# A change to a kernel

A Trainium2 kernel in Tile. Each change is traced through the code before it is run; then its result is given, and at the end why.

## The inputs

From the reference program:

~~~python
D_MODEL = 1024
BATCH = 1
SEQ = 2048
DEPTH = 1
PLE_DIM = 256
MIX_WIDTH = D_MODEL
NORM_EPS = 1e-6
D_FF = 4 * D_MODEL
GLA_WIDTH = MIX_WIDTH // 2
GLA_HEADS = 4
GLA_DV = GLA_WIDTH // GLA_HEADS
GLA_DK = GLA_DV // 2
GLA_KEY_WIDTH = GLA_HEADS * GLA_DK
GLA_GATE_RANK = 16
GLA_GATE_NORMALIZER = 16.0
GLA_CONV = 4
GLA_CHUNK = 64
GLA_COLS = 2 * GLA_KEY_WIDTH + 2 * GLA_WIDTH + GLA_GATE_RANK
GLA_SPLITS = (GLA_KEY_WIDTH, 2 * GLA_KEY_WIDTH, 2 * GLA_KEY_WIDTH + GLA_WIDTH, 2 * GLA_KEY_WIDTH + 2 * GLA_WIDTH)
RWKV_WIDTH = MIX_WIDTH - GLA_WIDTH
RWKV_HEAD = 64
RWKV_HEADS = RWKV_WIDTH // RWKV_HEAD
RWKV_DECAY_RANK = 32
RWKV_AAA_RANK = 32
RWKV_GATE_RANK = 96
RWKV_GN_EPS = 64e-5
RWKV_COLS = 3 * RWKV_WIDTH + RWKV_DECAY_RANK + RWKV_AAA_RANK + RWKV_GATE_RANK
RWKV_SPLITS = (RWKV_WIDTH, 2 * RWKV_WIDTH, 3 * RWKV_WIDTH, 3 * RWKV_WIDTH + RWKV_DECAY_RANK, 3 * RWKV_WIDTH + RWKV_DECAY_RANK + RWKV_AAA_RANK)
D_IN = GLA_COLS + RWKV_COLS
~~~

The reference program's inputs, by name, type and shape:

~~~text
x: float32 [1, 2048, 1024]
p: float32 [1, 1, 2048, 256]
ln_mix: float32 [1, 1024]
w_in: float32 [1, 1024, 3248]
gla_conv_w: float32 [1, 4, 1024]
gla_gk_w: float32 [1, 16, 256]
gla_gk_b: float32 [1, 256]
gla_norm_g: float32 [1, 128]
rwkv_mu: float32 [1, 1696]
rwkv_w0: float32 [1, 512]
rwkv_w2: float32 [1, 32, 512]
rwkv_a0: float32 [1, 512]
rwkv_a2: float32 [1, 32, 512]
rwkv_g2: float32 [1, 96, 512]
rwkv_k_k: float32 [1, 512]
rwkv_k_a: float32 [1, 512]
rwkv_r_k: float32 [1, 8, 64]
rwkv_gn_w: float32 [1, 512]
rwkv_gn_b: float32 [1, 512]
w_out: float32 [1, 1024, 1024]
ln_mlp: float32 [1, 1024]
w_ff1: float32 [1, 1024, 4096]
w_ff2: float32 [1, 4096, 1024]
ln_ple: float32 [1, 1024]
w_ple_gate: float32 [1, 1024, 1024]
w_ple_proj: float32 [1, 256, 1024]
ln_final: float32 [1024]
~~~

## The kernel

This version passes the check below. Parts that the changes do not touch are left out, as marked.

~~~python
from contextlib import ExitStack
import concourse.bass as bass
import concourse.tile as tile
from concourse import mybir
from concourse._compat import with_exitstack
from concourse.masks import make_identity
F32 = mybir.dt.float32
F32R = mybir.dt.float32r
I32 = mybir.dt.int32
U32 = mybir.dt.uint32
AF = mybir.ActivationFunctionType
ALU = mybir.AluOpType
AX = mybir.AxisListType
PSUM = bass.MemoryType.PSUM
P = 128
S = 2048
D = 1024
KT = 8
TB = 512
NB = S // TB
FF = 4096
FG = 8
AHEAD = 1
FETCH = 4
QF = 14
QS = 0.7
ZF = 5
ZS = 0.5
MF = 10
MS = 1
TAIL = 2
R_STEPS = 26
G_STEPS = 9
EPS = 1e-6
GN_EPS = 64e-5
DECAY = 0.6065306597126334
RSQRT_MAGIC = 0x5F3759DF
VEC_COLS = {}
# ... lines 39 to 46 left out
NV = _n
GLA_Q, GLA_K, GLA_V, GLA_G = 0, 2, 4, 8
RW_R, RW_K, RW_V = 12, 16, 20
NZ = 24
@with_exitstack
def tile_hybrid_block(ctx: ExitStack, tc: tile.TileContext, a: dict, out: bass.AP):
    nc = tc.nc
    V, A, G, T = nc.vector, nc.scalar, nc.gpsimd, nc.tensor
    const = ctx.enter_context(tc.tile_pool(name="const", bufs=1))
    sb = ctx.enter_context(tc.tile_pool(name="sb", bufs=1))
    ps = ctx.enter_context(tc.tile_pool(name="ps", bufs=1, space=PSUM))
    counter = [0]
    stage = ["c"]
    def st(shape, tag, bufs, dtype=F32):
        counter[0] += 1
        return sb.tile(shape, dtype, tag=tag, bufs=bufs, name=f"{stage[0]}.{tag}_{counter[0]}")
    def pt(tag, bufs, n=512):
        counter[0] += 1
        t = ps.tile([P, 512], F32, tag=tag, bufs=bufs, name=f"{stage[0]}.{tag}_{counter[0]}")
        return t[:, :n] if n < 512 else t
    def g2(n=TB):
        return st([P, 520], "g2", 10)[:, :n]
    def ht(n=TB, dtype=F32):
        return st([P, 520], "h", 8, dtype)[:, :n]
    def cx(n=TB, dtype=F32):
        return st([P, 520], "x", 32, dtype)[:, :n]
    def gx(n=512):
        return pt("gx", 4, n)
    def ct(shape, name, dtype=F32):
        return const.tile(shape, dtype, tag=name, name=name)
    def ld(dst, src):
        nc.sync.dma_start(dst, src)
    vec = ct([P, NV], "vec")
    ld(vec, a["vec"])
    def vc(name, i=0):
        lo, _ = VEC_COLS[name]
        return vec[:, lo + i : lo + i + 1]
    def vr(name):
        lo, hi = VEC_COLS[name]
        return vec[:, lo:hi]
    ident = ct([P, P], "ident")
    make_identity(nc, ident)
# ... lines 89 to 105 left out
    for half in range(2):
        for q in range(4):
            m = mask[64 * half : 64 * half + 64, 64 * q : 64 * q + 64]
            G.affine_select(
                out=m, in_=m, pattern=[[1, 64]], base=0 if q in (0, 3) else -1,
                channel_multiplier=-1, compare_op=ALU.is_ge, fill=0.0,
            )
    LEVELS = (16, 8, 4, 2, 1)
    lmask = {}
    def level_mask(s):
        def f():
            m = g2(64)
            G.memset(m, 1.0)
            G.affine_select(
                out=m, in_=m, pattern=[[-2 * s, 64 // s], [0, s]], base=0,
                channel_multiplier=1, compare_op=ALU.is_ge, fill=0.0,
            )
            G.affine_select(
                out=m, in_=m, pattern=[[2 * s, 64 // s], [0, s]], base=s - 1,
                channel_multiplier=-1, compare_op=ALU.is_ge, fill=0.0,
            )
            lmask[s] = ct([P, 64], f"lm{s}", U32)
            V.tensor_copy(lmask[s], m)
        return f
    convh = ct([P, 32], "convh")
    V.tensor_scalar(convh, vr("conv"), 0.5, None, ALU.mult)
    omu = ct([P, 14], "omu")
    V.tensor_scalar(omu, vr("mu"), -1.0, 1.0, ALU.mult, ALU.add)
    w0h = ct([P, 4], "w0h")
    V.tensor_scalar(w0h, vr("w0"), 0.5, None, ALU.mult)
    a0h = ct([P, 4], "a0h")
    V.tensor_scalar(a0h, vr("a0"), 0.5, None, ALU.mult)
    kah = ct([P, 4], "kah")
    V.tensor_scalar(kah, vr("k_a"), 0.5, None, ALU.mult)
    ka1 = ct([P, 4], "ka1")
    V.tensor_scalar(ka1, vr("k_a"), -0.5, 1.0, ALU.mult, ALU.add)
    ngh = ct([P, 1], "ngh")
    V.tensor_scalar(ngh, vr("norm_g"), 0.5, None, ALU.mult)
    w2s = cx(TB, F32R)[:96]
    a2s = cx(TB, F32R)[:96]
    gks = cx(256, F32R)[:96]
    g2h = cx(TB, F32R)[:96]
    g2l = cx(TB, F32R)[:96]
    def low_rank():
        for dst, key in ((w2s, "rwkv_w2"), (a2s, "rwkv_a2")):
            raw = g2()[:96]
            for q in range(3):
                ld(raw[32 * q : 32 * q + 32], a[key])
            V.tensor_copy(dst, raw)
            V.tensor_tensor(out=dst[64:96], in0=raw[64:96], in1=dst[64:96], op=ALU.subtract)
        raw = g2()[:96]
        G.memset(raw, 0.0)
        for q in range(3):
            ld(raw[32 * q : 32 * q + 16, :256], a["gla_gk_w"])
        V.tensor_copy(gks, raw[:, :256])
        V.tensor_tensor(out=gks[64:96], in0=raw[64:96, :256], in1=gks[64:96], op=ALU.subtract)
        raw = g2()[:96]
        ld(raw, a["rwkv_g2"])
        V.tensor_copy(g2h, raw)
        V.tensor_tensor(out=g2l, in0=raw, in1=g2h, op=ALU.subtract)
    gst = ct([P, 4, P], "gst")
    G.memset(gst, 0.0)
    qzero = [ct([P, 2, 2, 64], f"qz{x}") for x in range(2)]
    for t in qzero:
        G.memset(t, 0.0)
    rst = ct([P, 4, 64], "rst")
    G.memset(rst, 0.0)
    def dram(name, shape):
        return [tc.dram_tile(shape, F32, name=f"{name}{b}") for b in range(NB)]
    d_ar, d_bk = dram("d_ar", [P, 4, 2 * TB]), dram("d_bk", [P, 4, 2 * TB])
    d_v, d_bv, d_g = (dram(n, [P, 4, TB]) for n in ("d_v", "d_bv", "d_g"))
    d_gq, d_gk, d_gb = (dram(n, [P, 2, TB]) for n in ("d_gq", "d_gk", "d_gb"))
    d_gv, d_gg = (dram(n, [P, 4, TB]) for n in ("d_gv", "d_gg"))
    d_o = dram("d_o", [P, KT, TB])
    def rsqrt(v, n, tag):
        half = st([P, n], tag + "i", 1, I32)
        V.tensor_scalar(half, v.bitcast(I32), 1, None, ALU.logical_shift_right)
        yi = st([P, n], tag + "y", 2, I32)
        V.tensor_scalar(yi, half, -1, RSQRT_MAGIC, ALU.mult, ALU.add)
        y = yi.bitcast(F32)
        t = st([P, n], tag + "t", 1)
        for _ in range(3):
            V.tensor_tensor(out=t, in0=y, in1=y, op=ALU.mult)
            V.scalar_tensor_tensor(t, t, -0.5, v, ALU.mult, ALU.mult)
            V.scalar_tensor_tensor(y, t, 1.5, y, ALU.add, ALU.mult)
        return y
    wcount = [0]
    loaded = []
    def take_w():
        return loaded.pop(0)
    def load_w(src):
        raw = st([P, 1024], "wr", 3)
        ld(raw, src)
        parts = []
        for x in range(2):
            r = raw[:, 512 * x : 512 * x + 512]
            hi, lo = st([P, 512], "wh", 5, F32R), st([P, 512], "wl", 5, F32R)
            A.copy(hi, r)
            eng = G if wcount[0] % 2 and stage[0][0] == "z" else V
            wcount[0] += 1
            eng.tensor_tensor(out=lo, in0=r, in1=hi, op=ALU.subtract)
            parts.append((hi, lo))
        return parts
    def xt():
        return cx(TB, F32R)
    def split_x(x, gain=None, hi=None):
        hi, lo = hi or xt(), xt()
        if gain is None:
            A.copy(hi, x)
            V.tensor_tensor(out=lo, in0=x, in1=hi, op=ALU.subtract)
        else:
            A.activation(hi, x, AF.Copy, scale=gain)
            V.scalar_tensor_tensor(lo, x, gain, hi, ALU.mult, ALU.subtract)
        return hi, lo
    def mm3(acc, w, i, xs, start, stop, m=P):
        off = (i % 4) * P
        wh, wl = (t[:, off : off + m] for t in w[i // 4])
        T.matmul(acc, wh, xs[0], start=start, stop=False)
        T.matmul(acc, wh, xs[1], start=False, stop=False)
        T.matmul(acc, wl, xs[0], start=False, stop=stop)
    def thin(acc, w, x):
        for m in (0, 64):
            T.matmul(acc[m : m + 64], w[:, m : m + 64], x, start=True, stop=True)
    def panel(w, xs, m=P):
        acc = pt("mm", 4)
        for k in range(KT):
            mm3(acc[:m], w, k, xs[k], k == 0, k == KT - 1, m)
            if k == KT // 2 - 1:
                tick()
        return acc
    class Norm:
        def __init__(self):
            self.acc = None
            self.n = 0
        def add(self, h):
            if self.acc is None:
                self.acc = st([P, TB], "nacc", 2)
                A.activation(self.acc, h, AF.Square)
            else:
                sq = g2()
                A.activation(sq, h, AF.Square)
                V.tensor_tensor(out=self.acc, in0=self.acc, in1=sq, op=ALU.add)
            self.n += 1
        def rstd(self):
            self.sums()
            return self.spread()
        def sums(self):
            c = gx(4)
            for t in range(4):
                thin(c[:, t : t + 1], self.acc[:, t * P : t * P + P], ones1)
            v = st([P, 4], "nv", 2)
            V.tensor_scalar(v, c, 1.0 / D, EPS, ALU.mult, ALU.add)
            self.y = rsqrt(v, 4, "nr")
        def spread(self):
            y = self.y
            b = gx()
            for t in range(4):
                T.transpose(b[:, t * P : t * P + P], y[:, t : t + 1].to_broadcast([P, P]), ident)
            bs = st([P, TB], "nb", 2)
            A.copy(bs, b)
            return bs
    lastc = {}
    early = {}
    pcs = {}
    def z_units(b):
        units = []
        z = {}
        def fetch(k):
            while z["got"] < min(k + FETCH, KT if b == 0 else 2 * KT):
                x = g2()
                ld(x, a["xT"][b, :, z["got"] % KT, :])
                z["x"].append(x)
                z["got"] += 1
            return z["x"][k]
        def square(k):
            return lambda: z["n"].add(fetch(k))
        def rstd():
            z["n"].sums()
            pcs[b] = st([P, 4, 8], "pc", 4)
        def spread():
            z["bs"] = z["n"].spread()
        def operand(k):
            def f():
                if b == 0:
                    z["xs"].append(split_x(fetch(k), vc("ln_mix", k), hi()))
                else:
                    x = fetch(KT + k)
                    V.scalar_tensor_tensor(x, x, vc("ln_mix", k), z["bs"], ALU.mult, ALU.mult)
                    z["xs"].append(split_x(x, hi=hi()))
            return f
        z.update(n=Norm(), xs=[], x=[], got=0)
        hi = lambda: ht(TB, F32R) if b % 2 == 0 else None
        squares, operands = [square(k) for k in range(KT)], [operand(k) for k in range(KT)]
        early[b] = named(f"z{b}", operands) if b == 0 else (
            named(f"z{b}", squares + [rstd]), named(f"z{b}", [spread] + operands))
        def project(m=P):
            return panel(take_w(), z["xs"], m)
        def scaled(out, acc, m=P):
            if b == 0:
                V.tensor_tensor(out=out, in0=acc[:m], in1=z["bs"][:m], op=ALU.mult)
            else:
                A.copy(out, acc[:m])
        def normed(acc, m=P):
            if b > 0:
                return acc
            y = g2()
            scaled(y[:m], acc, m)
            return y
        def shift(y, m, mi):
            t = g2()
            A.activation(t[:m], y[:m], AF.Copy, scale=omu[:m, mi : mi + 1])
            mu = vc("mu", mi)[:m]
            V.scalar_tensor_tensor(t[:m, 1:], y[:m, 0 : TB - 1], mu, t[:m, 1:], ALU.mult, ALU.add)
            prev = lastc.get(("r", mi))
            if prev is not None:
                V.scalar_tensor_tensor(t[:m, 0:1], prev[:m], mu, t[:m, 0:1], ALU.mult, ALU.add)
            last = st([P, 1], f"lr{mi}", 2)
            A.copy(last[:m], y[:m, TB - 1 : TB])
            lastc[("r", mi)] = last
            return t
        def low_a():
# ... lines 327 to 331 left out
            def post():
# ... lines 333 to 362 left out
                for i in range(2):
                    V.tensor_tensor(out=xx[i], in0=xx[i], in1=ab[i], op=ALU.subtract)
                    for c in range(TB // P):
                        cs = slice(c * P, c * P + P)
                        V.tensor_tensor_scan(ab[i][:, cs], ones, xx[i][:, cs], 0.0, ALU.mult, ALU.add)
                    nc.sync.dma_start(d_gb[b][:, i], ab[i])
            return post
        def low_b():
            acc = project(96)
            def post():
# ... lines 373 to 378 left out
                for p in range(4):
# ... lines 380 to 385 left out
                    A.copy(g, pg)
                    nc.sync.dma_start(d_g[b][:, p], g)
            return post
        c8 = lambda t: t.rearrange("p (c t) -> p c t", t=64)
        m4 = lambda t: t.rearrange("p (m c t) -> p m c t", c=2, t=64)
        def rw_k(p):
            def f():
                k = shift(normed(project()), P, RW_K - RW_R + p)
                cols = slice(p * P, p * P + P)
                kq = g2()
                A.activation(kq, k, AF.Square, scale=vc("k_k", p))
                def post():
                    sp = gx(8)
                    for t in range(4):
                        thin(sp[:, 2 * t : 2 * t + 2], kq[:, t * P : t * P + P], bo2)
                    v = st([P, 8], "rnv", 1)
                    V.tensor_scalar(v, sp, 1e-24, None, ALU.max)
                    iv = rsqrt(v, 8, "rr")
                    ib = g2()
                    V.tensor_copy(ib.rearrange("p (t e) -> p t e", e=64), iv.unsqueeze(2).to_broadcast([P, 8, 64]))
                    pa = gx()
                    T.matmul(pa, a2s[:, cols], z["as"], start=True, stop=True)
                    an = g2()
                    A.activation(an, pa, AF.Tanh, bias=a0h[:, p : p + 1], scale=0.5)
                    kf = g2()
                    A.activation(kf, an, AF.Identity, bias=ka1[:, p : p + 1], scale=kah[:, p : p + 1])
                    A.activation(an, an, AF.Copy, bias=-0.5, scale=-0.5)
                    V.tensor_tensor(out=kf, in0=kf, in1=k, op=ALU.mult)
                    yield
                    ivb = gx()
                    for t in range(4):
                        T.transpose(ivb[:, t * P : t * P + P], ib[:, t * P : t * P + P], ident)
                    kkn = g2()
                    V.scalar_tensor_tensor(kkn, k, vc("k_k", p), ivb, ALU.mult, ALU.mult)
                    V.tensor_tensor(out=an, in0=an, in1=kkn, op=ALU.mult)
                    z["kkn"], z["an"], z["kf"] = kkn, an, kf
                return post
            return f
        def rw_r(p):
            def f():
                r = shift(normed(project()), P, p)
                cols = slice(p * P, p * P + P)
                def post():
                    pw = gx()
                    T.matmul(pw, w2s[:, cols], z["ws"], start=True, stop=True)
                    cs = g2()
                    A.activation(cs, pw, AF.Tanh, bias=w0h[:, p : p + 1], scale=0.5)
                    A.activation(cs, cs, AF.Copy, bias=0.5, scale=0.5)
                    V.tensor_tensor_scan(cs, rst64, cs, 0.0, ALU.mult, ALU.add)
                    ep = cx(520).rearrange("p (c t) -> p c t", t=65)
                    G.memset(ep[:, :, 0:1], 1.0)
                    A.activation(ep[:, :, 1:65], c8(cs), AF.Exp, scale=-DECAY)
                    A.activation(cs, cs, AF.Exp, scale=DECAY)
                    G.tensor_copy(pcs[b][:, p, :], ep[:, :, 64])
                    e4 = ep.rearrange("p (m c) t -> p m c t", c=2)
                    for x in range(2):
                        ms, cc = slice(2 * x, 2 * x + 2), slice(4 * x, 4 * x + 4)
                        ds_ = slice(TB * x, TB * x + TB)
                        ar, bk = g2(), g2()
                        av = ar.rearrange("p (m n) -> p m n", m=2)
                        V.tensor_tensor(
                            out=av[:, :, 64:192].rearrange("p m (c t) -> p m c t", c=2),
                            in0=m4(z["kkn"])[:, ms], in1=e4[:, ms, :, 0:64], op=ALU.mult)
                        V.tensor_tensor(
                            out=av.rearrange("p m (q t) -> p m q t", q=4)[:, :, 0:4:3, :],
                            in0=m4(r)[:, ms], in1=e4[:, ms, :, 1:65], op=ALU.mult)
                        nc.sync.dma_start(d_ar[b][:, p, ds_], ar)
                        bv = bk.rearrange("p (c n) -> p c n", n=P)
                        V.tensor_tensor(out=bv[:, :, 0:64], in0=c8(z["an"])[:, cc], in1=c8(cs)[:, cc], op=ALU.mult)
                        V.tensor_tensor(out=bv[:, :, 64:128], in0=c8(z["kf"])[:, cc], in1=c8(cs)[:, cc], op=ALU.mult)
                        nc.sync.dma_start(d_bk[b][:, p, ds_], bk)
                    V.scalar_tensor_tensor(r, r, vc("r_k", p), z["kf"], ALU.mult, ALU.mult)
                    z["rk"] = r
                return post
            return f
        def rw_v(p):
            def f():
                v = shift(normed(project()), P, RW_V - RW_R + p)
                def post():
                    nc.sync.dma_start(d_v[b][:, p], v)
                    pb = gx()
                    T.matmul(pb, bones, z["rk"], start=True, stop=True)
                    bv = g2()
                    V.tensor_tensor(out=bv, in0=v, in1=pb, op=ALU.mult)
                    nc.sync.dma_start(d_bv[b][:, p], bv)
                return post
            return f
        def conv(i):
            def f():
                acc = project()
                x = cx(TB + 3)
                prev = lastc.get(("c", i))
                if prev is None:
                    G.memset(x[:, 0:3], 0.0)
                else:
                    G.tensor_copy(x[:, 0:3], prev)
                scaled(x[:, 3:], acc)
                last = st([P, 3], f"lc{i}", 2)
                G.tensor_copy(last, x[:, TB : TB + 3])
                lastc[("c", i)] = last
                o = g2()
                A.activation(o, x[:, 3:], AF.Copy, scale=convh[:, 4 * i + 3 : 4 * i + 4])
                for j in range(3):
                    V.scalar_tensor_tensor(o, x[:, j : j + TB], convh[:, 4 * i + j : 4 * i + j + 1], o, ALU.mult, ALU.add)
                th = g2()
                A.activation(th, o, AF.Tanh)
                V.scalar_tensor_tensor(th, th, 1.0, o, ALU.add, ALU.mult)
                dst = d_gq[b][:, i] if i < GLA_K else d_gk[b][:, i - GLA_K] if i < GLA_V else d_gv[b][:, i - GLA_V]
                nc.sync.dma_start(dst, th)
            return f
        def gate(i):
            def f():
                y, th = normed(project()), g2()
                A.activation(th, y, AF.Tanh, scale=0.5)
                V.scalar_tensor_tensor(th, th, 1.0, y, ALU.add, ALU.mult)
                nc.sync.dma_start(d_gg[b][:, i - GLA_G], th)
            return f
        wz = a["w_z"]
        units += [(low_a, wz[NZ]), (low_b, wz[NZ + 1])]
        for p in range(4):
            units += [(rw_k(p), wz[RW_K + p]), (rw_r(p), wz[RW_R + p]), (rw_v(p), wz[RW_V + p])]
        units += [(conv(i), wz[i]) for i in range(GLA_G)]
        units += [(gate(i), wz[i]) for i in range(GLA_G, RW_R)]
        return named(f"z{b}", units)
    def gla_units(b, j):
        js = slice(j * P, j * P + P)
        u = []
        s_ = {}
        def load():
            q, k, bb = (st([P, 2, P], n, 1) for n in ("gq", "gk", "gb"))
            ld(q, d_gq[b][:, :, js])
            ld(k, d_gk[b][:, :, js])
            ld(bb, d_gb[b][:, :, js])
            v = st([P, 4, P], "gv", 1)
            ld(v, d_gv[b][:, :, js])
            s_.update(q=q, k=k, b=bb)
            dp = gx(4)
            qk = st([P, 2, P], "gqk", 3)
            V.tensor_tensor(out=qk, in0=q, in1=k, op=ALU.mult)
            for i in range(2):
                thin(dp[:, 2 * i : 2 * i + 2], qk[:, i], bo2)
            ds = st([P, 4], "gds", 1)
            V.tensor_copy(ds, dp)
            S_ = st([P, 4, P], "gS", 1)
            V.tensor_tensor(
                out=S_, in0=ident.unsqueeze(1).to_broadcast([P, 4, P]),
                in1=ds.unsqueeze(2).to_broadcast([P, 4, P]), op=ALU.mult,
            )
            s_["S"] = S_
            bank = gx()
            for h in range(4):
                T.transpose(bank[:, h * P : h * P + P], v[:, h], ident)
            vt = st([P, 4, P], "gvt", 1)
            A.copy(vt.rearrange("p h e -> p (h e)"), bank)
            s_["vt"] = vt
        u.append(load)
        def level(levels):
            def f():
                bank = gx(256 * len(levels))
                for x, s in enumerate(levels):
                    k, q = decayed(s, fine=True)
                    for i in range(2):
                        c0 = x * 256 + i * P
                        T.matmul(bank[:, c0 : c0 + P], k[:, i], q[:, i].rearrange("p e t -> p (e t)"), start=True, stop=True)
                for x, s in enumerate(levels):
                    n = P // (2 * s)
                    V.copy_predicated(
                        s_["S"].rearrange("p g (n h s) -> p g n h s", h=2, s=s)[:, :, :, 1, :],
                        lmask[s].rearrange("p (n s) -> p n s", s=s).unsqueeze(1).to_broadcast([P, 4, n, s]),
                        bank[:, x * 256 : x * 256 + 256].rearrange("p (g n s) -> p g n s", g=4, s=s),
                    )
            return f
        def decayed(s, fine=False):
            n = P // (2 * s)
            lv = lambda t: t.rearrange("p i (n h s) -> p i n h s", h=2, s=s)
            bb, kv, qv = lv(s_["b"]), lv(s_["k"]), lv(s_["q"])
            ref = bb[:, :, :, 0, s - 1 : s].to_broadcast([P, 2, n, s])
            e = st([P, 2, P], "ge", 2)
            ev = lv(e)
            V.tensor_tensor(out=ev[:, :, :, 0], in0=ref, in1=bb[:, :, :, 0], op=ALU.subtract)
            V.tensor_tensor(out=ev[:, :, :, 1], in0=bb[:, :, :, 1], in1=ref, op=ALU.subtract)
            A.activation(e, e, AF.Exp, scale=1.0 / 16.0)
            qk = st([P, 2, P], "gqk", 3)
            if fine:
                V.tensor_tensor(out=qk, in0=s_["k"], in1=e, op=ALU.mult)
                qz = qzero[LEVELS.index(s) % 2]
                for e_ in range(2):
                    er = slice(64 * e_, 64 * e_ + 64)
                    V.tensor_tensor(
                        out=qz[er, :, e_].rearrange("p i (n s) -> p i n s", s=s), in0=qv[er, :, :, 1], in1=ev[er, :, :, 1],
                        op=ALU.mult)
                return qk, qz
            V.tensor_tensor(out=lv(qk)[:, :, :, 0], in0=kv[:, :, :, 0], in1=ev[:, :, :, 0], op=ALU.mult)
            V.tensor_tensor(out=lv(qk)[:, :, :, 1], in0=qv[:, :, :, 1], in1=ev[:, :, :, 1], op=ALU.mult)
            return qk
        def coarse():
            banks = (gx(256), gx(256))
            S_ = s_["S"].rearrange("p (i e) t -> p e i t", e=2)
            for x, s in enumerate((64, 32)):
                qk = decayed(s)
                for h in range(4):
                    i, e_ = divmod(h, 2)
                    qc = qk[64 * e_ : 64 * e_ + 64, i]
# ... lines 589 to 593 left out
                for e_ in range(2):
                    for j0 in range(0, P, 2 * s):
                        A.copy(
                            S_[j0 : j0 + s, e_, :, j0 + s : j0 + 2 * s],
                            banks[e_][j0 : j0 + s, x * P : x * P + 2 * s].rearrange("p (i t) -> p i t", i=2))
        u.append(coarse)
        for s in range(0, len(LEVELS), 2):
            u.append(level(LEVELS[s : s + 2]))
        def chunk():
            bb, vt = s_["b"], s_["vt"]
# ... lines 604 to 638 left out
            s_["o"] = o
        u.append(chunk)
        def finish():
            o = s_["o"]
# ... lines 643 to 654 left out
            sg = st([P, 4, P], "gvt", 1)
            ld(sg, d_gg[b][:, :, js])
            V.scalar_tensor_tensor(
                sg.rearrange("p h e -> p (h e)"), bank, ngh, sg.rearrange("p h e -> p (h e)"), ALU.mult, ALU.mult)
            nc.sync.dma_start(d_o[b][:, 0:4, js], sg)
        u.append(finish)
        return u
    NJ = S // P
    dlt = [tc.dram_tile([32, 32, 32], F32, name=f"dlt{x}") for x in range(NJ)]
    dtt = [tc.dram_tile([32, 32, 32], F32, name=f"dtt{x}") for x in range(NJ)]
    dtp = [tc.dram_tile([16, 32, 32], F32, name=f"dtp{x}") for x in range(NJ)]
    TT = ct([P, 8, 64], "TT")
    G.memset(TT, 0.0)
    lo, hi = slice(0, 64), slice(64, 128)
    halves = (lo, hi)
    def rwkv_units(b, j):
        js = slice(j * P, j * P + P)
# ... lines 672 to 674 left out
        def load():
            js2 = slice(j * 256, j * 256 + 256)
            we, wo, bk = (st([P, 4, 2, P], n, 1) for n in ("rwe", "rwo", "rbk"))
            f3 = lambda t: t.rearrange("z p c n -> z p (c n)")
            ld(f3(bk)[lo], d_bk[b][lo, :, js2])
            for x in range(2):
                for p in range(4):
                    ld(bk[hi, p, :, 64 * x : 64 * x + 64],
                       d_bk[b][hi, p, js2].rearrange("z (c n) -> z c n", n=P)[:, :, 64 - 64 * x : 128 - 64 * x])
            ld(f3(we)[lo], d_ar[b][lo, :, js2])
            ld(f3(wo)[hi], d_ar[b][hi, :, js2])
            v = st([P, 4, P], "rv", 1)
            ld(v, d_v[b][:, :, js])
            s_.update(we=we, wo=wo, bk=bk, v=v)
            s_["gb"] = st([P, 4, 2, P], "rgb", 1)
            s_["pe"] = st([P, 2, 4, 64], "rpe", 1)
            s_["po"] = st([P, 2, 4, 64], "rpo", 1)
        u.append(load)
        def gram(pp):
            def f():
# ... lines 695 to 712 left out
        def solve():
            gbv = s_["gb"].rearrange("z p c n -> z p (c n)")
            dl = dlt[job].rearrange("(k e p c) s t -> k e s p c t", k=2, e=2, p=4)
            for e in range(2):
                for k in range(2):
                    rows = slice(64 * e + 32 * k, 64 * e + 32 * k + 32)
                    for c in range(2):
                        co = 64 + 64 * c + 32 * k
                        nc.sync.dma_start(dl[k, e, :, :, c, :], gbv[rows, :, co : co + 32])
            lt = st([P, 32, 32], "rlt", 1)
            for r in range(4):
                ld(lt[32 * r : 32 * r + 32], dlt[job])
            s_["lt"] = lt
        def trans():
# ... lines 727 to 740 left out
            for c in range(2):
                A.copy(s_["pe"][hi, c], tv[halves[c], 0])
                V.tensor_copy(s_["po"][lo, c], tv[halves[c], 1])
        def rows(t0, t1):
            def f():
# ... lines 746 to 755 left out
                for t in range(t0, t1):
                    n, k = t // 4 + 1, slice(0 if t < 16 else 16, t + 1)
                    pr = st([P, 8, 32], "rpr", 1)
                    V.tensor_tensor(
# ... lines 760 to 771 left out
        def place():
# ... lines 773 to 775 left out
            for r in range(4):
                nc.sync.dma_start(dtt[job][:, r : r + 29 : 4, :], tt[32 * r : 32 * r + 32])
                nc.sync.dma_start(dtp[job][:, :, 8 * r : 8 * r + 8], tp[32 * r : 32 * r + 16])
            T11 = st([P, 4, 2, 32], "rT11", 1)
            dv = dtt[job].rearrange("(k e p q) s t -> k q e s p t", k=2, e=2, p=4)
            TTv = TT.rearrange("z (p e) t -> z e p t", e=2)
            for q in range(2):
                for k in range(2):
                    r0 = 64 * (1 - q) + 32 * k
                    for e in range(2):
                        ld(TTv[r0 : r0 + 32, e, :, 32 * k : 32 * k + 32], dv[k, q, e])
            dp = dtp[job].rearrange("(e p c) s t -> e s p c t", e=2, p=4)
            for e in range(2):
                ld(T11[64 * e : 64 * e + 32].rearrange("z p c t -> z (p c) t"), dp[e].rearrange("s p c t -> s (p c) t"))
            s_["T11"] = T11
        def join():
            T11 = s_["T11"]
            gbv = s_["gb"].rearrange("z p c n -> z p (c n)")
            w1s = st([P, 8, 32], "rwt", 1)
            for e in range(2):
                w1 = gx(P)
                ar = slice(64 * e, 64 * e + 32)
                for p in range(4):
                    for q in range(2):
                        r1 = 64 * (1 - q) + 32
                        co = 64 + 64 * q + 32
                        T.matmul(w1[r1 : r1 + 32, p * 32 : p * 32 + 32], gbv[ar, p, co : co + 32], T11[ar, p, q], start=True, stop=True)
                for r1 in (32, 96):
                    A.copy(
                        w1s[r1 : r1 + 32].rearrange("z (p e) (i r) -> z e p i r", e=2, r=4)[:, e],
                        w1[r1 : r1 + 32].rearrange("z (p r i) -> z p i r", p=4, r=4))
            yield
            w2 = gx(256)
            for h in range(8):
                for q in range(2):
                    r0 = 64 * (1 - q)
                    r1 = r0 + 32
                    hs = slice(h * 32, h * 32 + 32)
                    T.matmul(w2[r0 : r0 + 32, hs], w1s[r1 : r1 + 32, h], TT[r1 : r1 + 32, h, 32:64], start=True, stop=True)
            for q in range(2):
                r0 = 64 * (1 - q)
                A.copy(TT[r0 : r0 + 32, :, 32:64], w2[r0 : r0 + 32].rearrange("z (h t) -> z h t", h=8))
        hv = lambda t: t.rearrange("z (p e n) -> z e p n", e=2, n=64)
        def chain(c):
            def f():
# ... lines 821 to 824 left out
                if c == 0:
                    A.copy(P2[0][lo, 0], rst[lo])
                    A.copy(P2[1][hi, 0], rst[hi])
                    s_["y"] = st([P, 512], "ry", 1)
                xy = pt("gx", 4)
# ... lines 830 to 837 left out
                uv = ub.rearrange("z (p e) -> z p e", p=4)
                A.copy(P2[0][lo, c], uv[lo])
                V.tensor_copy(P2[1][hi, c], uv[hi])
                yield
                db = gx(256)
# ... lines 843 to 847 left out
                if c == 0:
                    V.tensor_tensor(out=P2[0][lo, 1], in0=wt[lo], in1=pcb[lo], op=ALU.mult)
                    V.tensor_tensor(out=P2[1][hi, 1], in0=wt[hi], in1=pcb[hi], op=ALU.mult)
                V.tensor_tensor(out=rst, in0=wt, in1=pcb, op=ALU.mult)
                y2 = gx(256)
                for h, p, e in heads:
                    er = halves[e]
                    T.matmul(y2[er, p * 64 : p * 64 + 64], s_["gb"][er, p, c, 64 * c : 64 * c + 64], P2[e][er, c, p], start=True, stop=True)
                for e in range(2):
                    V.tensor_tensor(
                        out=hv(s_["y"][yr])[:, e], in0=hv(xs[yr])[:, e],
                        in1=y2[halves[e]].rearrange("z (p n) -> z p n", n=64), op=ALU.add)
            return f
        def norm():
            y = s_["y"]
            y3 = y.rearrange("z (h e) -> z h e", h=8)
            mu = st([P, 8], "rmu", 1)
            V.tensor_reduce(mu, y3, AX.X, ALU.add)
            V.tensor_scalar(mu, mu, 1.0 / 64.0, None, ALU.mult)
            V.tensor_tensor(out=y3, in0=y3, in1=mu.unsqueeze(2).to_broadcast([P, 8, 64]), op=ALU.subtract)
            sq = st([P, 512], "rv", 1)
            A.activation(sq, y, AF.Square)
            v = st([P, 8], "rvv", 1)
            V.tensor_reduce(v, sq.rearrange("z (h e) -> z h e", h=8), AX.X, ALU.add)
            V.tensor_scalar(v, v, 1.0 / 64.0, GN_EPS, ALU.mult, ALU.add)
            rs = rsqrt(v, 8, "rn")
            V.tensor_tensor(out=y3, in0=y3, in1=rs.unsqueeze(2).to_broadcast([P, 8, 64]), op=ALU.mult)
            yield
            bank = gx()
            for p in range(4):
                T.transpose(bank[:, p * P : p * P + P], y[:, p * P : p * P + P], ident)
            bg = st([P, 2, 4, P], "rlt", 1)
            bv, g = bg[:, 0], bg[:, 1]
            ld(bv, d_bv[b][:, :, js])
            ld(g, d_g[b][:, :, js])
            o = st([P, 4, P], "rxs", 1)
            for p in range(4):
                A.activation(o[:, p], bank[:, p * P : p * P + P], AF.Identity, bias=vc("gn_b", p), scale=vc("gn_w", p))
            V.tensor_tensor(out=o, in0=o, in1=bv, op=ALU.add)
            V.tensor_tensor(out=o, in0=o, in1=g, op=ALU.mult)
            nc.sync.dma_start(d_o[b][:, 4:8, js], o)
        u += [gram(0), gram(1), solve, trans]
        u += [rows(1, 6), rows(6, 10), rows(10, 13), rows(13, 16), rows(16, 20), rows(20, 25), rows(25, 32)]
        u += [place, idle, join, chain(0), chain(1), norm]
        return u
    def idle():
        pass
    def chain_jobs(units, letter, b):
        for j in range(TB // P):
            for f in units(b, j):
                stage[0] = f"{letter}{b}{j}"
                g = f()
                if g is not None:
                    for _ in g:
                        yield
                        stage[0] = f"{letter}{b}{j}"
                yield
    def mix(b):
        return [
            (chain_jobs(rwkv_units, "r", b), R_STEPS * (TB // P)),
            (chain_jobs(gla_units, "g", b), G_STEPS * (TB // P)),
        ]
    H = {}
    def out_units(b):
        u = []
        s_ = {}
        def prep():
            xs = []
            for k in range(KT):
                o = g2()
                ld(o, d_o[b][:, k])
                xs.append(split_x(o))
            s_["xs"] = xs
            H[b] = {"h": [], "n": Norm(), "xs": []}
        u.append(prep)
        def f_(n):
            def f():
                x = g2()
                ld(x, a["xT"][b, :, n, :])
                acc = panel(take_w(), s_["xs"])
                h = ht()
                V.tensor_tensor(out=h, in0=x, in1=acc, op=ALU.add)
                H[b]["h"].append(h)
                H[b]["n"].add(h)
                H[b]["xs"].append(split_x(h, vc("ln_mlp", n)))
            return f
        for n in range(KT):
            u.append((f_(n), a["w_o"][n]))
        return named(f"o{b}", u)
    def ffn_units(b):
        u = []
        s_ = {}
        def prep():
            s_["xs"] = H[b]["xs"]
            H[b]["xs"] = []
        u.append(prep)
        def up(g, i):
            def f():
                acc = panel(take_w(), s_["xs"])
                first = g == 0 and i == 0
                if first:
                    H[b]["n"].sums()
                def post():
                    if first:
                        s_["bs"] = H[b]["n"].spread()
                        H[b]["n"] = Norm()
                    r = g2()
                    V.tensor_tensor(out=r, in0=acc, in1=s_["bs"], op=ALU.mult)
                    V.scalar_tensor_tensor(r, r, 0.0, r, ALU.max, ALU.mult)
                    s_.setdefault(g, [None] * FG)[i] = split_x(r)
                if g == 0 and i < 2:
                    return post
                post()
            return f
        def down(g, n):
            def f():
                acc = panel(take_w(), s_[g])
                h = H[b]["h"][n]
                V.tensor_tensor(out=h, in0=h, in1=acc, op=ALU.add)
                if g == FF // P // FG - 1:
                    H[b]["n"].add(h)
                    H[b]["xs"].append(split_x(h, vc("ln_ple", n)))
            return f
        for g in range(FF // P // FG):
            for i in range(FG):
                u.append((up(g, i), a["w_1"][g * FG + i]))
            for n in range(KT):
                u.append((down(g, n), a["w_2"][g, n]))
        return named(f"f{b}", u)
    def ple_units(b):
        u = []
        s_ = {}
        def prep():
            s_["xs"] = H[b]["xs"]
            s_["p"] = []
            for k in range(2):
                x = g2()
                ld(x, a["pT"][b, :, k, :])
                s_["p"].append(split_x(x))
        u.append(prep)
        def gated(n, acc):
            pr = pt("mm", 4)
            for k in range(2):
                mm3(pr, s_["wp"], (n % 4) * 2 + k, s_["p"][k], k == 0, k == 1)
            th = g2()
            V.tensor_tensor(out=th, in0=acc, in1=s_["bs"], op=ALU.mult)
            A.activation(th, th, AF.Tanh, scale=0.5)
            V.scalar_tensor_tensor(th, th, 1.0, pr, ALU.add, ALU.mult)
            h = H[b]["h"][n]
            V.scalar_tensor_tensor(h, th, 0.5, h, ALU.mult, ALU.add)
            H[b]["n"].add(h)
        def first():
            accs = [panel(take_w(), s_["xs"])]
            H[b]["n"].sums()
            accs.append(panel(take_w(), s_["xs"]))
            s_["bs"] = H[b]["n"].spread()
            H[b]["n"] = Norm()
            s_["wp"] = take_w()
            for n in range(2):
                gated(n, accs[n])
        def f_(n):
            def f():
                if n % 4 == 0:
                    s_["wp"] = take_w()
                gated(n, panel(take_w(), s_["xs"]))
            return f
        wg, wp = a["w_g"], a["w_p"]
        u.append((first, wg[0], wg[1], wp[0]))
        for n in range(2, KT):
            u.append((f_(n), *((wp[n // 4],) if n % 4 == 0 else ()), wg[n]))
        def fin():
            bs = H[b]["n"].rstd()
            for k in range(KT):
                h = H[b]["h"][k]
                V.scalar_tensor_tensor(h, h, vc("ln_final", k), bs, ALU.mult, ALU.mult)
                nc.sync.dma_start(out[b, :, k, :], h)
        done[b] = named(f"p{b}", [fin])
        return named(f"p{b}", u)
    done = {}
    def block(b):
        o = out_units(b)
        return o[:2] + done.get(b - 1, []) + o[2:] + ffn_units(b) + ple_units(b)
    flow = {"slot": 0, "slots": 1, "side": []}
    def tick():
        flow["slot"] += 1
        name = stage[0]
        for x in flow["side"]:
            while x[2] < x[1] and x[2] * (flow["slots"] - TAIL) < flow["slot"] * x[1]:
                next(x[0], None)
                x[2] += 1
        stage[0] = name
    def steps(post):
        g = post()
        if g is not None:
            yield from g
    def run(segments):
        srcs = [w for m, _ in segments for u in m for w in u[2]]
        got = taken = 0
        late = []
        for m, side in segments:
            flow.update(slot=0, slots=2 * sum(len(u[2]) > 0 for u in m), side=[[g, n, 0] for g, n in side])
            for name, f, w in m:
                taken += len(w)
                stage[0] = name
                while got < min(len(srcs), taken + AHEAD):
                    loaded.append(load_w(srcs[got]))
                    got += 1
                post = f()
                for x in list(late):
                    stage[0], g = x
                    if next(g, late) is late:
                        late.remove(x)
                if post is not None:
                    late.append((name, steps(post)))
                if w:
                    tick()
            for x in flow["side"]:
                for _ in x[0]:
                    pass
    def named(name, units):
        units = [u if isinstance(u, tuple) else (u,) for u in units]
        return [(name, u[0], u[1:]) for u in units]
    z = [z_units(b) for b in range(NB)]
    def weave(units, first, step, extra):
        extra, at, got = list(extra), first, []
        for i, u in enumerate(units):
            got.append(u)
            while extra and i >= at:
                got.append(extra.pop(0))
                at += step
        return got + extra
    def ahead(units, b):
        n = len(units)
        return weave(weave(units, n - ZF, ZS, early[b][1]), n - QF, QS, early[b][0])
    masks = named("c", [level_mask(s) for s in LEVELS])
    run([
        (early[0] + z[0][:1] + named("c", [low_rank]) + weave(ahead(z[0][1:], 1), MF, MS, masks), []),
        (ahead(z[1], 2) + ahead(z[2], 3) + z[3], mix(0)),
        (block(0), mix(1)),
        (block(1), mix(2)),
        (block(2), mix(3)),
        (block(3) + done[3], []),
    ])
def pack(inputs):
    import numpy as np
    i = {k: np.asarray(v) for k, v in inputs.items()}
    w_in = i["w_in"][0]
    g, r = w_in[:, :1536], w_in[:, 1552:]
    low_a = np.concatenate(
        [r[:, 1536:1600], w_in[:, 1536:1552], np.zeros((D, 48), w_in.dtype)], axis=1)
    low_b = np.concatenate([r[:, 1600:1696], np.zeros((D, 32), w_in.dtype)], axis=1)
    wz = np.concatenate([g, r[:, :1536], low_a, low_b], axis=1)
    def panels(w):
        k, n = w.shape
        return np.ascontiguousarray(
            w.reshape(k // P, P, n // P, P).transpose(2, 1, 0, 3).reshape(n // P, P, k))
    def cols(v):
        return v.reshape(-1, P).T
    mu = i["rwkv_mu"][0]
    pad = lambda v: np.concatenate([v, np.zeros(P - v.shape[0], v.dtype)])
    conv = i["gla_conv_w"][0].reshape(4, 8, P).transpose(2, 1, 0).reshape(P, 32)
    vec = np.concatenate([
# ... lines 1110 to 1114 left out
    ], axis=1)
    w2 = i["w_ff2"][0].reshape(FF // P // FG, FG, P, KT, P).transpose(0, 3, 2, 1, 4)
    wp = i["w_ple_proj"][0].reshape(2, P, 2, 4, P).transpose(2, 1, 3, 0, 4)
    c = np.ascontiguousarray
    return {
        "xT": c(i["x"][0].reshape(NB, TB, KT, P).transpose(0, 3, 2, 1)),
        "pT": c(i["p"][0, 0].reshape(NB, TB, 2, P).transpose(0, 3, 2, 1)),
        "w_z": panels(wz),
        "w_o": panels(i["w_out"][0]),
        "w_1": panels(i["w_ff1"][0]),
        "w_2": c(w2.reshape(FF // P // FG, KT, P, 1024)),
        "w_g": panels(i["w_ple_gate"][0]),
        "w_p": c(wp.reshape(2, P, 1024)),
        "vec": c(vec),
        "gla_gk_w": c(i["gla_gk_w"][0]),
# ... lines 1130 to 1133 left out
def kernel(**inputs):
# ... lines 1135 to 1139 left out
    aps = {
        k: nc.dram_tensor(k, v.shape, mybir.dt.from_np(v.dtype), kind="ExternalInput").ap()
        for k, v in arrays.items()
    }
    out = nc.dram_tensor("outT", (NB, P, KT, TB), F32, kind="ExternalOutput").ap()
# ... lines 1145 to 1150 left out
~~~

## The check

Each version is built for the chip and then run in the instruction-level simulator with its race detector on. The run must end, and the outputs must be finite and agree with the reference within bounds. A version can fail by a data race, a semaphore race, a deadlock, NaN or inf, wrong values, a read of memory that it has not written, or a refusal by the build. The simulator fills memory that was never written with NaN and refuses most reads of bytes that still belong to an earlier tile. Tile gives a tile its slot at its first write; tiles of one tag take their slots in the order in which the code first writes them, while other ready work may be reordered; a deadlock over slots is found when the kernel is built.

## Change 1, to the kernel above

~~~diff
--- before.py
+++ after.py
@@ -191,21 +191,45 @@
         return y
     wcount = [0]
     loaded = []
+    wcache = {}
+    pending = []
     def take_w():
         return loaded.pop(0)
+    def w_tile(dtype):
+        return st([P, 1024], "w", 8, dtype)
+    def store_w():
+        while pending:
+            dst, t = pending.pop(0)
+            nc.sync.dma_start(dst, t.bitcast(F32))
     def load_w(src):
-        raw = st([P, 1024], "wr", 3)
+        key, src = src
+        parts = []
+        if key in wcache:
+            store_w()
+            for x in range(2):
+                t = w_tile(F32R)
+                ld(t.bitcast(F32), wcache[key][x])
+                parts.append((t[:, :512], t[:, 512:]))
+            return parts
+        raw = w_tile(F32)
         ld(raw, src)
-        parts = []
+        store_w()
+        wcache[key] = []
         for x in range(2):
             r = raw[:, 512 * x : 512 * x + 512]
-            hi, lo = st([P, 512], "wh", 5, F32R), st([P, 512], "wl", 5, F32R)
+            t = w_tile(F32R)
+            hi, lo = t[:, :512], t[:, 512:]
             A.copy(hi, r)
             eng = G if wcount[0] % 2 and stage[0][0] == "z" else V
             wcount[0] += 1
             eng.tensor_tensor(out=lo, in0=r, in1=hi, op=ALU.subtract)
             parts.append((hi, lo))
+            d = tc.dram_tile([P, 1024], F32, name=f"wc_{key[0]}_{'_'.join(map(str, key[1:]))}_{x}")
+            wcache[key].append(d)
+            pending.append((d, t))
         return parts
+    def wsrc(name, *at):
+        return (name, *at), a[name][at if len(at) > 1 else at[0]]
     def xt():
         return cx(TB, F32R)
     def split_x(x, gain=None, hi=None):
@@ -500,7 +524,7 @@
                 V.scalar_tensor_tensor(th, th, 1.0, y, ALU.add, ALU.mult)
                 nc.sync.dma_start(d_gg[b][:, i - GLA_G], th)
             return f
-        wz = a["w_z"]
+        wz = [wsrc("w_z", i) for i in range(NZ + 2)]
         units += [(low_a, wz[NZ]), (low_b, wz[NZ + 1])]
         for p in range(4):
             units += [(rw_k(p), wz[RW_K + p]), (rw_r(p), wz[RW_R + p]), (rw_v(p), wz[RW_V + p])]
@@ -932,7 +956,7 @@
                 H[b]["xs"].append(split_x(h, vc("ln_mlp", n)))
             return f
         for n in range(KT):
-            u.append((f_(n), a["w_o"][n]))
+            u.append((f_(n), wsrc("w_o", n)))
         return named(f"o{b}", u)
     def ffn_units(b):
         u = []
@@ -970,9 +994,9 @@
             return f
         for g in range(FF // P // FG):
             for i in range(FG):
-                u.append((up(g, i), a["w_1"][g * FG + i]))
+                u.append((up(g, i), wsrc("w_1", g * FG + i)))
             for n in range(KT):
-                u.append((down(g, n), a["w_2"][g, n]))
+                u.append((down(g, n), wsrc("w_2", g, n)))
         return named(f"f{b}", u)
     def ple_units(b):
         u = []
@@ -1011,7 +1035,7 @@
                     s_["wp"] = take_w()
                 gated(n, panel(take_w(), s_["xs"]))
             return f
-        wg, wp = a["w_g"], a["w_p"]
+        wg, wp = [wsrc("w_g", n) for n in range(KT)], [wsrc("w_p", n) for n in range(2)]
         u.append((first, wg[0], wg[1], wp[0]))
         for n in range(2, KT):
             u.append((f_(n), *((wp[n // 4],) if n % 4 == 0 else ()), wg[n]))
~~~

### Trace

1. The hunks in order.
 - `load_w`: tags "wr" (3 slots), "wh" and "wl" (5 each) give way to one tag "w" with 8 slots of [P, 1024]. New are `wcache`, `pending`, `store_w`, DRAM tiles `wc_...`, and a hit path that loads split weights back.
 - `wsrc`: a source becomes a pair (key, AP).
 - `z_units`: `wz` becomes a list of 26 pairs.
 - `out_units`, `ffn_units`: sources for "w_o", "w_1" and "w_2" go through `wsrc`.
 - `ple_units`: `wg` becomes a list of 8 pairs and `wp` a list of 2.

2. Space. Before: 3 x 4096 + 5 x 2048 + 5 x 2048 = 32768 bytes per partition. After: 8 x 4096 = 32768. The pool does not grow. DRAM holds 26 + 8 + 32 + 32 + 8 + 2 = 108 panels, two tiles each of 128 x 1024 x 4 = 524288 bytes, about 113 MB. The Trainium skill gives 24 GiB per pair of cores, so space closes.

3. Does the new source form survive the unit tuples? `u.append((f_(n), wsrc("w_o", n)))` gives `u[1:] = ((key, ap),)`, and `srcs = [... for w in u[2]]` takes the pair whole. `key, src = src` unpacks it. In `(f_(n), *((wp[n // 4],) if n % 4 == 0 else ()), wg[n])` the star opens only the outer tuple, so the pair stays whole. `len(w)` still counts weights: 1, 2 for n = 4, and 3 for `first`. For "w_2", `at` is (g, n), so the index is `a["w_2"][g, n]`, as before. For single indices `at[0]` is used. `wz[NZ + 1]` is index 25 of 26.

4. Keys and names. Key ("w_1", 10) yields `wc_w_1_10_0` and `_1`; ("w_2", 1, 0) yields `wc_w_2_1_0_0`. The array name in the prefix and the fixed number of indices per array keep the names distinct. No printed tag is "w" apart from the new one; "rwt" and the like differ.

5. Contents of a panel. The cold path writes hi into `t[:, :512]` and lo into `t[:, 512:]`, for x = 0 from raw columns 0:512 and x = 1 from 512:1024. `parts` is [(hi0, lo0), (hi1, lo1)]. `mm3` picks `w[i // 4]` and offset `(i % 4) * P`, 0 to 384, with width up to 128; this stays inside each 512-column half. The hit path loads `wcache[key][x]` whole and cuts it at the same column. Both `wcache[key].append(d)` and `pending.append((d, t))` pair x with its own tile. In ple, `(n % 4) * 2 + k` reaches 7, giving `w[1]` at offset 384, in range.

6. Is every cached panel written before it is read back? A cold load of panel n leaves two entries in `pending`; the next load, cold or hit, drains them. First trip: low_a's panel 24 is loaded, then panel 25's load issues its raw DMA and stores panel 24's two tiles. Last cold z panel: index 11 of z[0], drained at the start of z[1]'s first load, which is a hit on panel 24. That hit calls `store_w()` before its own `ld`. The first hit on panel 11 comes 25 loads later. Last cold of all: ("w_g", 7) in block(0); block(1)'s first load is a hit on ("w_o", 0) and drains it. All 108 panels first appear before any repeat of their array, and nothing is left pending.

7. Does completion order hold? The store and the reload are both on the sync queue, and the skill's DMA page says that the same queue does not order two DMAs, so a semaphore is needed. The DRAM tiles come from `tc.dram_tile`, the same kind of object as `d_ar` or `dlt`, whose write-then-read is already ordered by Tile's tracked dependencies. The reload gets a wait on the store. The store also reads SBUF tile t, and it counts as an accessor, so t's slot is not given away before the store lands. Matmuls reading t beside the store are read against read.

8. DMA dtype. The skill's DMA page says that a float32r destination always casts, and that a cast needs GpSimd. Does either new DMA hit this? The store uses `t.bitcast(F32)` into an F32 DRAM tile; the load writes `t.bitcast(F32)` from F32. Both sides are F32, with no cast, legal on sync. The bits are those already split by the engines, so the products match the uncached ones. Whether the build wants an F32R operand to come straight from a rounding engine write is a rule that the Trainium skill does not state; it remains a small open risk.

9. Slots, ordinary trip. Cold order per load is raw, ta, tb. With AHEAD = 1, the panel in use holds 2 slots, the next one holds 2 plus raw: 5 of 8. Hits need 4. Raw dies after the second subtraction.

10. Slots, worst trip: `first` in ple of block 0. Panel wg0 was loaded a unit ahead; then `taken` rises by 3 and wg1, wp0 and wg2 load before `f()`. First writes: raw0, t0a, t0b, raw1, t1a, t1b, raw2, t2a, t2b, raw3, t3a, t3b. Raws 0 to 2 die early. At t3a the live tiles are t0, t1, t2 (6), raw3 (7) and t3a (8). t3b finds none free. Is this a cycle? raw3 cannot die, since its second half feeds t3b. But t0a dies after panel wg0's matmuls and its store. Those matmuls need `s_["xs"]` and t0 only; the store was emitted in wg1's load. Neither needs t3b, and Tile may place them while t3b waits. So t3b gets its slot, and this trip closes.

11. The following trips. wp0's second tile stays until `gated(3)`. For n = 2, wg3 loads: wp0 1, wg2 2, wg3 3 = 6. For n = 3, wp1 loads: wp0 1, wg3 2, wp1 3 = 6. For n = 4 `taken` rises by 2: wg4 and wg5 load, with wp1 2, wg4 2, wg5 3 = 7. In blocks 1 to 3 `first` needs 4 panels x 2 = 8 tiles with no raw, exactly 8.

12. A pending store as the holder: `ld(raw, src)` precedes `store_w()`. Could raw need a slot that only that later store frees? At that point the undrained tiles are only the previous panel's 2; the older ones have their stores already emitted. With at most 6 held before a raw in step 10, raw gets a seventh. No cycle. In the hit path the store comes first.

13. Engine neighbours. `A.copy(hi, r)` and the subtraction on G or V touch SBUF only, with the same shapes [P, 512]. Sync carries more DMAs, each waiting on work placed earlier by the scheduler. No PSUM tag changes; removed tags take with them only slot waits, which tag "w" restates.

14. Weighing. The riskiest new access is the reload through `ld(t.bitcast(F32), wcache[key][x])`; it is closed by `store_w()` ahead of it and the dependency on the DRAM tile. The tightest slot count is the trip in step 10, closed by wg0's readers being independent of t3b. No certain fault was found; the remaining doubt is a builder rule on F32R data that arrives by DMA. The forecast is a pass.

Verdict before the run: it passes the check (chance of passing: 75 in 100).

### Result

The version passed the check. It also gave the right result on a Trainium2 chip.

## Why change 1 passed

A near version produced NaN or inf:

~~~text
NonfiniteError: wc_w_z_11_0_2001 has 131072 nan elements, 100%
~~~

From that version to this one:

~~~diff
--- before.py
+++ after.py
@@ -206,4 +206,5 @@
         parts = []
         if key in wcache:
+            store_w()
             for x in range(2):
                 t = w_tile(F32R)
~~~

Stores are deferred: a cold `load_w` only does `pending.append((d, t))`, and a later `load_w` call writes the tile out. The weak place is a cold load followed by hits.

In the first segment, z[0] loads 26 panels in the order 24, 25, the 12 RWKV panels, then 0 to 11, so ("w_z", 11) is the last cold one. The next load is a hit on ("w_z", 24) for z[1]. The added `store_w()` under `if key in wcache:` drains panel 11 there, 25 loads before its own first hit. Both transfers name the same DRAM tile, so Tile's dependency makes the reload wait for the store.

The near version lacks only that line. There, z[1], z[2] and z[3] are all hits, and the next cold load is ("w_o", 0) in block(0). Panel 11 is read back three times before anything writes it. The message fits: `wc_w_z_11_0_2001 has 131072 nan elements, 100%` is the first DRAM tile of that panel, and 131072 is 128 x 1024, the whole tile. The NaN is the simulator's fill of unwritten memory. By the code, ("w_g", 7), the last cold panel of block(0), would never be stored in the near version, because only hits follow it (not run that far).

The trace in hindsight. The forecast was right. Step 6 decided it: it named panel 11 as the last cold z panel, the hit on panel 24 that "calls `store_w()` before its own `ld`", and ("w_g", 7) as the last cold panel of all. Those are the places the near version loses. 

The result settles the doubt in steps 8 and 14: F32R operands that arrive through a bitcast DMA were accepted by the build and gave the right result on the chip. It also settles the slot question of steps 10 to 12: the trip where the second tile of the fourth panel finds all 8 slots held did not deadlock. Step 10 relied on Tile placing the wg0 matmuls while that tile waited, which the build bears out. No step rested on left-out lines.

To carry over. When a cache's write-back is deferred to the next call, check that every path through that call drains the queue, and follow the last miss before a run of hits up to its own first re-read.
